# A change to a kernel

A Trainium2 kernel in Tile. Each change is traced through the code before it is run; then its result is given, and at the end why.

## The inputs

From the reference program:

~~~python
D_MODEL = 1024
BATCH = 1
SEQ = 2048
DEPTH = 1
DEC_BATCH = 1
DEC_SEQ = 1024
PAST_LEN = 128
CONV_WIDTH = 512
CONV_KERNEL = 31
N_HEADS = 4
HEAD_DIM = 64
V_DIM = 2 * HEAD_DIM
ATTN_WIDTH = N_HEADS * V_DIM
QK_WIDTH = N_HEADS * 2 * HEAD_DIM
ROPE_THETA = 10000.0
Q_BLOCK = 128
ALPHA = (2.0 * DEPTH) ** 0.25
BETA = (8.0 * DEPTH) ** -0.25
LN_EPS = 1e-5
SPLIT_SIZES = (CONV_WIDTH, CONV_WIDTH, CONV_WIDTH,
               QK_WIDTH, QK_WIDTH, ATTN_WIDTH,
               ATTN_WIDTH,
               D_MODEL, D_MODEL)
IN_WIDTH = sum(SPLIT_SIZES)
SPLIT_POINTS = tuple(int(v) for v in np.cumsum(SPLIT_SIZES)[:-1])
kernel_name = "hybrid_conformer_diffattn_encoder"
_first_inputs = setup_inputs
_narrow_inputs = setup_inputs
~~~

The reference program's inputs, by name, type and shape:

~~~text
x_prompt: float32 [1, 2048, 1024]
x_sample: float32 [1, 1024, 1024]
w_in: float32 [1, 1024, 5632]
b_in: float32 [1, 5632]
conv_dw: float32 [1, 31, 512]
conv_dw_b: float32 [1, 512]
conv_ln_g: float32 [1, 512]
conv_ln_b: float32 [1, 512]
w_conv_proj: float32 [1, 512, 1024]
b_conv_proj: float32 [1, 1024]
lam_q1: float32 [1, 64]
lam_k1: float32 [1, 64]
lam_q2: float32 [1, 64]
lam_k2: float32 [1, 64]
subln_g: float32 [1, 128]
w_attn_o: float32 [1, 512, 1024]
w_out: float32 [1, 1024, 1024]
b_out: float32 [1, 1024]
ln_g: float32 [1, 1024]
ln_b: float32 [1, 1024]
~~~

## The kernel

This version passes the check below.

~~~python
import math
from collections import defaultdict
from contextlib import ExitStack
import numpy as np
import concourse.bass as bass
import concourse.tile as tile
from concourse import mybir
from concourse._compat import with_exitstack
F32 = mybir.dt.float32
F32R = mybir.dt.float32r
AF = mybir.ActivationFunctionType
ALU = mybir.AluOpType
PSUM = bass.MemoryType.PSUM
DRAM = bass.MemoryType.DRAM
P = 128
DM = 1024
KT = DM // P
CW = 512
CT = CW // P
TAPS = 31
HALO = (TAPS - 1) // 2
NH = 4
HD = 64
TB = 1024
LENS = (2048, 1024)
LAM_INIT = 0.8 - 0.6 * math.exp(-0.3 * 0)
ALPHA = 2.0 ** 0.25
EPS = 1e-5
SCALE = 1.0 / math.sqrt(HD)
KAPPA = 2.0 ** -11
LAGS = (6, 4)
NE = 8
NST = NH * sum(LENS) // P
ROOT_MAX = 1.8446742e19
GLU_A, GLU_B, CGATE, Q, K, V, AGATE, MCONV, MATTN = 0, 2, 4, 6, 8, 10, 12, 14, 18
@with_exitstack
def encoder_kernel(ctx: ExitStack, tc: tile.TileContext, t: dict):
    nc = tc.nc
    const = ctx.enter_context(tc.tile_pool(name="const", bufs=1))
    dram = ctx.enter_context(tc.tile_pool(name="dram", bufs=1, space=DRAM))
    def cload(name, shape, src=None):
        s = const.tile(shape, F32, name=name)
        nc.sync.dma_start(s, t[name] if src is None else src)
        return s
    bin_sb = cload("b_in_cols", [P, 44])
    dw_sb = cload("conv_dw", [P, CT, TAPS])
    cvec = cload("conv_vecs", [P, 3, CT])
    bcp = cload("b_conv_proj", [P, KT])
    subg = cload("subln_g", [P, 1])
    ident = cload("ident", [P, P])
    lamv = cload("lam", [P, 4, HD], bass.AP(
        tensor=t["lam"].tensor, offset=t["lam"].offset, ap=[[0, P], [HD, 4], [1, HD]]))
    ones_c = const.tile([P, P], F32, name="ones_c")
    nc.vector.memset(ones_c, 1.0 / CW)
    ones1 = const.tile([P, P], F32, name="ones1")
    nc.vector.memset(ones1, 1.0)
    ones_r = const.tile([P, P], F32R, name="ones_r")
    nc.vector.tensor_copy(ones_r, ones1)
    eps_t = const.tile([P, 1], F32, name="eps_t")
    nc.vector.memset(eps_t, EPS)
    zeros = const.tile([P, HALO], F32, name="zeros")
    nc.vector.memset(zeros, 0.0)
    lprod = const.tile([P, 2, HD], F32, name="lprod")
    nc.vector.tensor_mul(lprod, lamv[:, 0:4:2, :], lamv[:, 1:4:2, :])
    lsum = const.tile([P, 2], F32, name="lsum")
    nc.vector.reduce_sum(lsum, lprod, axis=mybir.AxisListType.X)
    nc.vector.tensor_scalar_min(lsum, lsum, 85.0)
    lexp = const.tile([P, 2], F32, name="lexp")
    nc.scalar.activation(lexp, lsum, AF.Exp)
    neglam = const.tile([P, 1], F32, name="neglam")
    nc.vector.tensor_sub(neglam, lexp[:, 1:2], lexp[:, 0:1])
    nc.vector.tensor_scalar_add(neglam, neglam, -LAM_INIT)
    nc.vector.tensor_scalar(neglam, neglam, 1e30, -1e30, op0=ALU.min, op1=ALU.max)
    lscale = const.tile([P, 1], F32, name="lscale")
    nc.vector.tensor_scalar(lscale, neglam, -1.0, 1.0, op0=ALU.mult, op1=ALU.max)
    nc.vector.tensor_max(lscale, lscale, neglam)
    nc.vector.reciprocal(lscale, lscale)
    kscale = const.tile([P, 1], F32, name="kscale")
    nc.vector.tensor_scalar_mul(kscale, lscale, KAPPA)
    thr = const.tile([P, 1], F32, name="thr")
    nc.vector.tensor_scalar_mul(thr, lscale, ROOT_MAX)
    nc.vector.tensor_mul(thr, thr, thr)
    epsl = const.tile([P, 1], F32, name="epsl")
    nc.vector.tensor_scalar_mul(epsl, lscale, math.sqrt(EPS))
    nc.vector.tensor_mul(epsl, epsl, epsl)
    nc.vector.tensor_scalar_max(epsl, epsl, 1e-35)
    gsub = const.tile([P, 1], F32, name="gsub")
    nc.vector.tensor_scalar_mul(gsub, subg, 1.0 - LAM_INIT)
    qd, kd, vd, sd, ud, cgd, agd, mcd, mad, ogd = ([] for _ in range(10))
    for g, L in enumerate(LENS):
        qd.append([dram.tile([2, P, L], F32, name=f"qd{g}_{h}") for h in range(NH)])
        kd.append([dram.tile([2, P, L], F32, name=f"kd{g}_{h}") for h in range(NH)])
        vd.append(dram.tile([2, L // P, P, CW], F32, name=f"vd{g}"))
        sd.append([dram.tile([P, L], F32, name=f"sd{g}_{i}") for i in range(CT)])
        ud.append([dram.tile([P, L + 2 * HALO], F32, name=f"ud{g}_{i}") for i in range(CT)])
        cgd.append([dram.tile([P, L], F32, name=f"cgd{g}_{i}") for i in range(CT)])
        agd.append([dram.tile([P, L], F32, name=f"agd{g}_{i}") for i in range(CT)])
        mcd.append([dram.tile([P, L], F32, name=f"mcd{g}_{i}") for i in range(KT)])
        mad.append([dram.tile([P, L], F32, name=f"mad{g}_{i}") for i in range(KT)])
        ogd.append([dram.tile([P, L], F32, name=f"ogd{g}_{i}") for i in range(NH)])
    def split(pool, tag, src, shape, bufs, lo_engine=None):
        hi = pool.tile(shape, F32R, name=tag + "h", bufs=bufs)
        lo = pool.tile(shape, F32R, name=tag + "l", bufs=bufs)
        nc.scalar.activation(hi, src, AF.Copy)
        (lo_engine or nc.vector).tensor_sub(lo, src, hi.bitcast(F32))
        return hi, lo
    def mm3(ps, a, b, first, last):
        (ah, al), (bh, bl) = a, b
        nc.tensor.matmul(ps, ah, bh, start=first, stop=False)
        nc.tensor.matmul(ps, al, bh, start=False, stop=False)
        nc.tensor.matmul(ps, ah, bl, start=False, stop=last)
    with ExitStack() as st:
        pool = lambda **k: st.enter_context(tc.tile_pool(reuse_waits="tile", **k))
        xp = pool(name="a_x", bufs=9)
        wp = pool(name="a_w", bufs=2)
        ev = pool(name="a_ev", bufs=2)
        psA = pool(name="a_ps", bufs=7, space=PSUM)
        psB = pool(name="a_ps2", bufs=1, space=PSUM)
        bv = ev.tile([P, CW], F32, name="bv", bufs=1)
        nc.sync.dma_start(bv, bass.AP(tensor=t["b_v"].tensor, offset=t["b_v"].offset, ap=[[0, P], [1, CW]]))
        def load_raw(src):
            raw = ev.tile([P, TB], F32, name="raw", bufs=4)
            nc.sync.dma_start(raw, src)
            return raw
        def load_w(c):
            hi = wp.tile([P, KT, 256], F32R, name="wh")
            lo = wp.tile([P, KT, 256], F32R, name="wl")
            for i in range(2):
                raw = load_raw(t["w_in"][c, :, 4 * i:4 * i + 4])
                ph, pl = hi[:, 4 * i:4 * i + 4], lo[:, 4 * i:4 * i + 4]
                raw = raw.rearrange("p (k f) -> p k f", f=256)
                nc.scalar.activation(ph, raw, AF.Copy)
                nc.gpsimd.tensor_sub(pl, raw, ph.bitcast(F32))
            return hi, lo
        def conv_chunk(g, n):
            t0 = n * 512
            acc = ev.tile([P, CT, 512], F32, name="acc", bufs=1)
            us = []
            for c in range(CT):
                u = ev.tile([P, 512 + 2 * HALO], F32, name="uc", bufs=3)
                nc.sync.dma_start(u, ud[g][c][:, t0:t0 + 512 + 2 * HALO])
                for k in range(TAPS):
                    src = u[:, k:k + 512]
                    if k == 0:
                        nc.vector.tensor_scalar(acc[:, c], src, dw_sb[:, c, 0:1], cvec[:, 0, c:c + 1],
                                                op0=ALU.mult, op1=ALU.add)
                    else:
                        nc.vector.scalar_tensor_tensor(acc[:, c], src, dw_sb[:, c, k:k + 1], acc[:, c],
                                                       op0=ALU.mult, op1=ALU.add)
                    yield
            sm = ev.tile([P, 512], F32, name="cvtmp", bufs=4)
            nc.gpsimd.tensor_add(sm, acc[:, 0], acc[:, 1])
            sm2 = ev.tile([P, 512], F32, name="cvtmp", bufs=4)
            nc.gpsimd.tensor_add(sm2, acc[:, 2], acc[:, 3])
            nc.gpsimd.tensor_add(sm, sm, sm2)
            yield
            mean = psB.tile([P, 512], F32, name="psB")
            nc.tensor.matmul(mean, ones_c, sm, start=True, stop=True)
            for c in range(CT):
                nc.vector.tensor_sub(acc[:, c], acc[:, c], mean)
                yield
            for c in range(CT):
                s = ev.tile([P, 512], F32, name="cvsq", bufs=2)
                nc.scalar.activation(s, acc[:, c], AF.Square)
                if c == 0:
                    q2 = s
                else:
                    nc.gpsimd.tensor_add(s, q2, s)
                    q2 = s
            yield
            var = psB.tile([P, 512], F32, name="psB")
            nc.tensor.matmul(var, ones_c, q2, start=True, stop=True)
            sd_ = ev.tile([P, 512], F32, name="cvtmp", bufs=4)
            nc.scalar.activation(sd_, var, AF.Sqrt, bias=eps_t)
            rs = ev.tile([P, 512], F32, name="cvtmp", bufs=4)
            nc.vector.reciprocal(rs, sd_)
            for _ in range(5):
                yield
            for c in range(CT):
                nc.vector.tensor_mul(acc[:, c], acc[:, c], rs)
                sg = ev.tile([P, 512], F32, name="cvsq", bufs=2)
                nc.scalar.activation(sg, acc[:, c], AF.Sigmoid, bias=cvec[:, 2, c:c + 1], scale=cvec[:, 1, c:c + 1])
                nc.vector.tensor_scalar(acc[:, c], acc[:, c], cvec[:, 1, c:c + 1], cvec[:, 2, c:c + 1],
                                        op0=ALU.mult, op1=ALU.add)
                nc.gpsimd.tensor_mul(acc[:, c], acc[:, c], sg)
                nc.sync.dma_start(sd[g][c][:, t0:t0 + 512], acc[:, c])
                yield
        convs = []
        def pump(n):
            while n and convs:
                if next(convs[0], "end") == "end":
                    convs.pop(0)
                else:
                    n -= 1
        order = []
        for i in range(2):
            order += [GLU_B + i, GLU_A + i]
        order += [K, K + 1, Q, Q + 1, V, V + 1, CGATE, CGATE + 1, AGATE, AGATE + 1]
        order += list(range(MCONV, MCONV + 4)) + list(range(MATTN, MATTN + 4))
        def etile(name="ev", shape=(P, 512), bufs=9, dt=F32):
            return ev.tile(list(shape), dt, name=name, bufs=bufs)
        def esplit(src):
            hi, lo = etile(dt=F32R), etile(dt=F32R)
            nc.scalar.activation(hi, src, AF.Copy)
            nc.vector.tensor_sub(lo, src, hi.bitcast(F32))
            return hi.bitcast(F32), lo.bitcast(F32)
        class Block:
            pass
        def evac(B, c, j, n, ps):
            g, f = B.g, 2 * c + j
            bias = bin_sb[:, f:f + 1]
            r0 = n * 512
            t0 = B.b * TB + r0
            if c in (GLU_B, GLU_B + 1):
                s = etile("glub", bufs=4)
                nc.scalar.activation(s, ps, AF.Sigmoid, bias=bias)
                B.glub[j, n] = s
            elif c in (GLU_A, GLU_A + 1):
                s = B.glub[j, n]
                nc.vector.scalar_tensor_tensor(s, ps, bias, s, op0=ALU.add, op1=ALU.mult)
                nc.sync.dma_start(ud[g][2 * (c - GLU_A) + j][:, HALO + t0:HALO + t0 + 512], s)
            elif c in (CGATE, CGATE + 1, AGATE, AGATE + 1):
                s, s2 = etile(), etile()
                nc.scalar.activation(s, ps, AF.Sigmoid, bias=bias)
                nc.vector.scalar_tensor_tensor(s2, ps, bias, s, op0=ALU.add, op1=ALU.mult)
                dst = cgd if c < AGATE else agd
                i = 2 * (c - (CGATE if c < AGATE else AGATE)) + j
                nc.sync.dma_start(dst[g][i][:, t0:t0 + 512], s2)
            elif c >= MCONV:
                s = etile()
                nc.scalar.activation(s, ps, AF.Sigmoid, bias=bias)
                dst, i = (mcd, 2 * (c - MCONV) + j) if c < MATTN else (mad, 2 * (c - MATTN) + j)
                nc.sync.dma_start(dst[g][i][:, t0:t0 + 512], s)
            else:
                h = 2 * (c - (Q if c < K else K)) + j
                q, sw, qc = etile(), etile(), etile()
                nc.scalar.activation(q, ps, AF.Identity, bias=bias)
                nc.vector.scalar_tensor_tensor(qc, ps, bias, B.cos[:, r0:r0 + 512], op0=ALU.add, op1=ALU.mult)
                for a in range(4):
                    d = a ^ 1
                    nc.sync.dma_start(sw[d * 32:(d + 1) * 32], q[a * 32:(a + 1) * 32])
                nc.gpsimd.tensor_mul(sw, sw, B.sin[:, r0:r0 + 512])
                nc.gpsimd.tensor_add(qc, qc, sw)
                qh, ql = esplit(qc)
                dst = qd if c < K else kd
                nc.sync.dma_start(dst[g][h][0, :, t0:t0 + 512], qh)
                nc.sync.dma_start(dst[g][h][1, :, t0:t0 + 512], ql)
        def evac_v(B, c, tt, ps):
            o = (c - V) * 256
            vt, vh, vl = (etile("v", (P, 256), 6, d) for d in (F32, F32R, F32R))
            nc.vector.tensor_add(vt, ps, bv[:, o:o + 256])
            nc.scalar.activation(vh, vt, AF.Copy)
            nc.vector.tensor_sub(vl, vt, vh.bitcast(F32))
            nc.sync.dma_start(vd[B.g][0, B.b * 8 + tt, :, o:o + 256], vh.bitcast(F32))
            nc.sync.dma_start(vd[B.g][1, B.b * 8 + tt, :, o:o + 256], vl.bitcast(F32))
        def load_x(bi, k, raw):
            hi = xp.tile([P, TB], F32R, name="xh")
            lo = xp.tile([P, TB], F32R, name="xl")
            nc.scalar.activation(hi, raw, AF.Copy)
            nc.vector.tensor_sub(lo, raw, hi.bitcast(F32))
            return hi, lo
        def start_block(bi):
            B = Block()
            B.bi, (B.g, B.b) = bi, blocks[bi]
            B.xs, B.glub = [], {}
            L = LENS[B.g]
            p0 = B.b * TB
            B.cos, B.sin = etile("cos", (P, TB), 1), etile("sin", (P, TB), 1)
            nc.sync.dma_start(B.cos, t["cos"][:, p0:p0 + TB])
            nc.sync.dma_start(B.sin, t["sin"][:, p0:p0 + TB])
            if B.b == 0:
                for c in range(CT):
                    nc.sync.dma_start(ud[B.g][c][:, 0:HALO], zeros)
                    nc.sync.dma_start(ud[B.g][c][:, HALO + L:], zeros)
            return B
        blocks = [(0, 0), (0, 1), (1, 0)]
        seq = [(bi, c) for bi in range(len(blocks)) for c in order]
        B = start_block(0)
        ws = [load_w(seq[0][1])]
        for k in range(KT):
            B.xs.append(load_x(0, k, load_raw(t["xT"][0, :, k, :])))
        for si, (bi, c) in enumerate(seq):
            w = ws.pop(0)
            last, first = c == order[-1], c == order[0]
            if si + 1 < len(seq):
                ws.append(load_w(seq[si + 1][1]))
            rate = 3 if bi == 0 else 5
            mm = lambda ps, j, n, k: mm3(ps, [wx[:, k, j * P:(j + 1) * P] for wx in w],
                                         [xx[:, n * 512:(n + 1) * 512] for xx in B.xs[k]], k == 0, k == KT - 1)
            jn = [(j, n) for j in range(2) for n in range(2)]
            if c in (V, V + 1):
                for tt in range(TB // P):
                    ps = psA.tile([P, 512], F32, name="psA")
                    for k in range(KT):
                        mm3(ps[:, :256], [xx[:, tt * P:(tt + 1) * P] for xx in B.xs[k]],
                            [wx[:, k] for wx in w], k == 0, k == KT - 1)
                    evac_v(B, c, tt, ps[:, :256])
                    pump(rate // 2)
            elif last or first:
                nxt = []
                raws = [load_raw(t["xT"][bi + 1, :, k, :]) for k in range(2)] if last and bi + 1 < len(blocks) else []
                pss = {x: psA.tile([P, 512], F32, name="psA") for x in jn}
                for k in range(KT):
                    for j, n in jn:
                        mm(pss[j, n], j, n, k)
                    if raws:
                        nxt.append(load_x(bi + 1, k, raws[k]))
                        if k + 2 < KT:
                            raws.append(load_raw(t["xT"][bi + 1, :, k + 2, :]))
                for j, n in jn:
                    evac(B, c, j, n, pss[j, n])
                pump(4 * rate)
                if nxt:
                    B = start_block(bi + 1)
                    B.xs = nxt
            else:
                for j, n in jn:
                    ps = psA.tile([P, 512], F32, name="psA")
                    for k in range(KT):
                        mm(ps, j, n, k)
                    evac(B, c, j, n, ps)
                    pump(rate)
            if c == GLU_A + 1:
                todo = [0, 1] if B.g else ([0] if B.b == 0 else [1, 2, 3])
                convs += [conv_chunk(B.g, n) for n in todo]
        pump(10 ** 6)
    stats = const.tile([P, 2, NST], F32, name="stats")
    col0 = [h * LENS[0] // P for h in range(NH)], [NH * LENS[0] // P + h * LENS[1] // P for h in range(NH)]
    with ExitStack() as st:
        pool = lambda **k: st.enter_context(tc.tile_pool(reuse_waits="tile", **k))
        kvp = pool(name="b_kv", bufs=2)
        ep = pool(name="b_e", bufs=NE)
        ap_ = pool(name="b_at", bufs=3)
        sm = pool(name="b_sm", bufs=4)
        psS = pool(name="b_s", bufs=2, space=PSUM)
        psT = pool(name="b_t", bufs=2, space=PSUM)
        psO = pool(name="b_o", bufs=2, space=PSUM)
        def load_kv(g, h):
            L = LENS[g]
            km, vv = [], []
            for c in range(2):
                kk = kvp.tile([P, 2048], F32R, name="km", bufs=4)
                for i in range(2):
                    nc.sync.dma_start(kk.bitcast(F32)[i * HD:(i + 1) * HD, :L], kd[g][h][i, c * HD:(c + 1) * HD, :])
                km.append(kk)
            for i in range(2):
                vx = kvp.tile([P, 16, P], F32R, name="vv", bufs=4)
                nc.sync.dma_start(vx.bitcast(F32)[:, :L // P, :],
                                  vd[g][i, :, :, h * P:(h + 1) * P].rearrange("t p e -> p t e"))
                vv.append(vx)
            return km, vv
        class Pair:
            def __init__(self, g, h, qp):
                self.g, self.h, self.qp, self.L = g, h, qp, LENS[g]
                self.steps, self.lag = self.L // 256, LAGS[g]
                self.at, self.e, self.mx = 10 ** 6, {}, {}
                self.col = col0[g][h] + 2 * qp
            def load(self, kv):
                self.km, self.vv = kv
                self.qt = []
                for c in range(2):
                    for i in range(2):
                        qq = kvp.tile([P, 256], F32R, name=f"qq{c}{i}", bufs=2)
                        for r in range(2):
                            nc.sync.dma_start(qq.bitcast(F32)[r * HD:(r + 1) * HD, :],
                                              qd[self.g][self.h][i, c * HD:(c + 1) * HD, self.qp * 256:self.qp * 256 + 256])
                        self.qt.append(qq)
        def score(p, j, c, hf):
            if hf == 0:
                p.e[j, c] = ep.tile([P, 2048], F32, name="e")
                p.mx[j, c] = sm.tile([P, 2], F32, name="mx")
            mx = p.mx[j, c]
            s = psS.tile([P, 1024], F32, name="s")
            for n in range(2):
                k0 = hf * 1024 + n * 512
                for i in range(2):
                    nc.tensor.matmul(s[:, n * 512:(n + 1) * 512], p.qt[2 * c + i][:, j * P:(j + 1) * P],
                                     p.km[c][:, k0:k0 + 512], start=i == 0, stop=i == 1)
            nc.vector.tensor_scalar(p.e[j, c][:, hf * 1024:(hf + 1) * 1024], s, -SCALE,
                                    mx[:, hf - 1:hf] if hf else None, op0=ALU.mult, op1=ALU.min,
                                    accum_out=mx[:, hf:hf + 1])
        def soften(p, j, c):
            nh = p.L // 1024
            e = p.e[j, c][:, :p.L]
            if c == 0:
                sc = stats[:, 1, p.col + j:p.col + j + 1]
            else:
                sc = sm.tile([P, 1], F32, name="ssum")
            nc.scalar.activation(e, e, AF.Exp, bias=p.mx[j, c][:, nh - 1:nh], scale=-1.0, accum_out=sc)
            return sc
        def combine(p, j, sc):
            e, e0 = p.e[j, 1][:, :p.L], p.e[j, 0][:, :p.L]
            cc = sm.tile([P, 1], F32, name="cc")
            nc.vector.reciprocal(cc, sc)
            nc.gpsimd.tensor_mul(cc, cc, stats[:, 1, p.col + j:p.col + j + 1])
            nc.gpsimd.tensor_scalar(e, e, cc, neglam, op0=ALU.mult, op1=ALU.mult)
            nc.gpsimd.tensor_add(e0, e0, e)
        def turn(p, kg):
            tp = psT.tile([P, 2, 256], F32, name="tp")
            for i in range(2):
                for j in range(2):
                    kt = kg * 2 + i
                    nc.tensor.transpose(tp[:, i, j * P:(j + 1) * P], p.e[j, 0][:, kt * P:(kt + 1) * P], ident)
            ah = ap_.tile([P, 2, 256], F32R, name="ah")
            nc.scalar.activation(ah, tp, AF.Copy)
            return tp, ah
        def rest(tp, ah):
            al = ap_.tile([P, 2, 256], F32R, name="al")
            nc.vector.tensor_sub(al, tp, ah.bitcast(F32))
            return al
        def product(p, kg, ah, al):
            if kg == 0:
                p.ops = psO.tile([P, 512], F32, name="ops")
            for i in range(2):
                kt = kg * 2 + i
                mm3(p.ops[:, :256], (p.vv[0][:, kt], p.vv[1][:, kt]), (ah[:, i], al[:, i]), kt == 0, kt == p.L // P - 1)
        def squares(p):
            ot = sm.tile([P, 256], F32, name="ot", bufs=2)
            nc.scalar.activation(ot, p.ops[:, :256], AF.Copy)
            nc.sync.dma_start(ogd[p.g][p.h][:, p.qp * 256:p.qp * 256 + 256], ot)
            sq = sm.tile([P, 256], F32, name="sq", bufs=2)
            nc.scalar.activation(sq, ot, AF.Square, scale=kscale)
            return sq
        def sums(p, sq):
            for j in range(2):
                nc.tensor.matmul(p.ops[:, 256 + j:257 + j], sq[:, j * P:(j + 1) * P], ones1[:, 0:1], start=True, stop=True)
            nc.vector.tensor_copy(stats[:, 0, p.col:p.col + 2], p.ops[:, 256:258])
        pairs = [Pair(g, h, qp) for g in range(2) for h in range(NH) for qp in range(LENS[g] // 256)]
        todo, ready = [], []
        for p in pairs:
            todo += [(p, j, c, hf) for j in range(2) for c in range(2) for hf in range(p.L // 1024)]
            ready += [(p, i) for i in range(p.steps)]
        eng = mybir.EngineType
        with tc.manual_schedule(engines={eng.PE, eng.DVE, eng.Activation, eng.Pool}):
            now, kv, before, live = 0, {}, None, [0]
            pairs[0].load(load_kv(0, 0))
            for x in pairs[:1]:
                kv[x.g, x.h] = (x.km, x.vv)
            early, mid, late = defaultdict(list), defaultdict(list), defaultdict(list)
            while todo or ready or before or max(late, default=0) > now:
                now += 1
                for f in early.pop(now, ()):
                    f()
                if todo and (todo[0][3] or live[0] < NE):
                    p, j, c, hf = todo.pop(0)
                    live[0] += hf == 0
                    if (j, c, hf) == (0, 0, 0):
                        nxt = pairs.index(p) + 1
                        if nxt < len(pairs):
                            x = pairs[nxt]
                            if (x.g, x.h) not in kv:
                                kv[x.g, x.h] = load_kv(x.g, x.h)
                            x.load(kv[x.g, x.h])
                    score(p, j, c, hf)
                    if (j, c, hf) == (1, 1, p.L // 1024 - 1):
                        p.at = now + p.lag
                    if hf == p.L // 1024 - 1:
                        def f(p=p, j=j, c=c, now=now):
                            sc = soften(p, j, c)
                            if c == 1:
                                def f():
                                    combine(p, j, sc)
                                    live[0] -= 1
                                early[now + 2].append(f)
                        mid[now + 1].append(f)
                for again in range(2):
                    cur = None
                    if ready and ready[0][0].at + ready[0][1] <= now:
                        w, kg = ready.pop(0)
                        cur = w, kg, *turn(w, kg)
                        live[0] -= kg == w.steps - 1 and 2
                    if not again:
                        for f in mid.pop(now, ()):
                            f()
                    if before:
                        product(*before)
                        w, kg = before[:2]
                        if kg == w.steps - 1:
                            sq = squares(w)
                            late[now + 1].append(lambda w=w, sq=sq: sums(w, sq))
                    before = cur and (cur[0], cur[1], cur[3], rest(*cur[2:]))
                    if not (ready and ready[0][0].at + ready[0][1] < now):
                        break
                for f in late.pop(now, ()):
                    f()
    s0, s1 = stats[:, 0], stats[:, 1]
    nc.vector.reciprocal(s1, s1)
    for _ in range(2):
        nc.vector.scalar_tensor_tensor(s0, s1, 1.0 / KAPPA, s0, op0=ALU.mult, op1=ALU.mult)
    rr = const.tile([P, NST], F32, name="rr")
    nc.vector.tensor_scalar(rr, s0, 1.0 / P, epsl, op0=ALU.mult, op1=ALU.add)
    nc.vector.reciprocal(rr, rr)
    nc.vector.tensor_scalar(s0, s0, thr, lscale, op0=ALU.is_le, op1=ALU.mult)
    nc.vector.tensor_mul(s1, s1, s0)
    nc.scalar.activation(rr, rr, AF.Sqrt)
    nc.vector.tensor_mul(rr, rr, s1)
    rrh = const.tile([P, NST], F32R, name="rrh")
    nc.vector.tensor_copy(rrh, rr)
    nc.vector.tensor_sub(rr, rr, rrh.bitcast(F32))
    with ExitStack() as st:
        wr = st.enter_context(tc.tile_pool(name="c_w", bufs=1))
        io = st.enter_context(tc.tile_pool(name="c_io", bufs=2))
        mp = st.enter_context(tc.tile_pool(name="c_m", bufs=1))
        psY = st.enter_context(tc.tile_pool(name="c_y", bufs=4, space=PSUM))
        psZ = st.enter_context(tc.tile_pool(name="c_z", bufs=4, space=PSUM))
        def load_res(name, nk):
            hi = wr.tile([P, nk, DM], F32R, name=name + "_h")
            lo = wr.tile([P, nk, DM], F32R, name=name + "_l")
            for k in range(nk):
                raw = io.tile([P, DM], F32, name="xr", bufs=5)
                nc.sync.dma_start(raw, t[name][:, k, :])
                nc.scalar.activation(hi[:, k], raw, AF.Copy)
                nc.gpsimd.tensor_sub(lo[:, k], raw, hi[:, k].bitcast(F32))
            return hi, lo
        def bload(name):
            s = wr.tile([P, DM], F32, name=name + "_b")
            nc.sync.dma_start(s, bass.AP(tensor=t[name].tensor, offset=t[name].offset, ap=[[0, P], [1, DM]]))
            return s
        wc = load_res("w_conv_proj", CT)
        wo = load_res("w_attn_o", NH)
        bo, lg, lb = bload("b_out"), bload("ln_g"), bload("ln_b")
        for g, L in enumerate(LENS):
            for b in range(L // 512):
                t0 = b * 512
                uh, og = [], []
                for i in range(CT):
                    for d1, d2, dst, tg in ((sd, cgd, uh, "u"), (ogd, agd, og, "o")):
                        x1 = io.tile([P, 512], F32, name="x1")
                        nc.sync.dma_start(x1, d1[g][i][:, t0:t0 + 512])
                        x2 = io.tile([P, 512], F32, name="x2")
                        nc.sync.dma_start(x2, d2[g][i][:, t0:t0 + 512])
                        if tg == "u":
                            nc.vector.tensor_mul(x1, x1, x2)
                        else:
                            rb = psZ.tile([P, 512], F32, name="z")
                            for n, r in enumerate((rrh.bitcast(F32), rr)):
                                dg = io.tile([P, 4, P], F32R, name="dg")
                                for j in range(4):
                                    qi = col0[g][i] + 4 * b + j
                                    nc.gpsimd.tensor_scalar(dg[:, j], ident, r[:, qi:qi + 1], 0.0, op0=ALU.mult, op1=ALU.add)
                                nc.tensor.matmul(rb, ones_r, dg.rearrange("p a b -> p (a b)"), start=n == 0, stop=n == 1)
                            nc.vector.scalar_tensor_tensor(x1, x1, gsub, x2, op0=ALU.mult, op1=ALU.mult)
                            nc.vector.tensor_mul(x1, x1, rb)
                        dst.append(split(mp, tg, x1, [P, 512], 4))
                mg = []
                for f in range(KT):
                    yc = psY.tile([P, 512], F32, name="y")
                    for k in range(CT):
                        mm3(yc, (wc[0][:, k, f * P:(f + 1) * P], wc[1][:, k, f * P:(f + 1) * P]), uh[k],
                            k == 0, k == CT - 1)
                    ya = psY.tile([P, 512], F32, name="y")
                    for k in range(NH):
                        mm3(ya, (wo[0][:, k, f * P:(f + 1) * P], wo[1][:, k, f * P:(f + 1) * P]), og[k],
                            k == 0, k == NH - 1)
                    mc = io.tile([P, 512], F32, name="mc")
                    nc.sync.dma_start(mc, mcd[g][f][:, t0:t0 + 512])
                    ma = io.tile([P, 512], F32, name="ma")
                    nc.sync.dma_start(ma, mad[g][f][:, t0:t0 + 512])
                    nc.vector.scalar_tensor_tensor(mc, yc, bcp[:, f:f + 1], mc, op0=ALU.add, op1=ALU.mult)
                    nc.vector.tensor_mul(ma, ya, ma)
                    nc.gpsimd.tensor_add(mc, mc, ma)
                    mg.append(split(mp, "m", mc, [P, 512], KT + 1))
                xrs, bsts = [], []
                for tt in range(4):
                    r0 = (0 if g == 0 else LENS[0]) + t0 + tt * P
                    xr = io.tile([P, DM], F32, name="xr", bufs=5)
                    nc.sync.dma_start(xr, t["x"][r0:r0 + P, :])
                    nc.vector.scalar_tensor_tensor(xr, xr, ALPHA, bo, op0=ALU.mult, op1=ALU.add)
                    xrs.append(xr)
                    bsts.append(io.tile([P, 2, 6], F32, name="bst", bufs=5))
                for n in range(2):
                    zs = [psZ.tile([P, 512], F32, name="z") for _ in range(4)]
                    for k in range(KT):
                        raw = io.tile([P, 512], F32, name="zraw")
                        nc.sync.dma_start(raw, t["w_out"][:, k, n * 512:(n + 1) * 512])
                        wzt = split(io, "z", raw, [P, 512], 3, nc.gpsimd)
                        mh, ml = mg[k]
                        for tt in range(4):
                            mm3(zs[tt], (mh[:, tt * P:(tt + 1) * P], ml[:, tt * P:(tt + 1) * P]), wzt, k == 0, k == KT - 1)
                    for tt in range(4):
                        xr = xrs[tt]
                        nc.vector.tensor_add(xr[:, n * 512:(n + 1) * 512], xr[:, n * 512:(n + 1) * 512], zs[tt])
                        nc.vector.bn_stats(bsts[tt][:, n], xr[:, n * 512:(n + 1) * 512])
                for tt in range(4):
                    xr, bst = xrs[tt], bsts[tt]
                    mv = io.tile([P, 4], F32, name="mv")
                    nc.vector.bn_aggr(mv[:, 0:2], bst)
                    nc.scalar.activation(mv[:, 2:3], mv[:, 1:2], AF.Sqrt, bias=eps_t)
                    nc.vector.reciprocal(mv[:, 2:3], mv[:, 2:3])
                    nc.vector.scalar_tensor_tensor(mv[:, 3:4], mv[:, 0:1], -1.0, mv[:, 2:3], op0=ALU.mult, op1=ALU.mult)
                    nc.scalar.activation(xr, xr, AF.Identity, bias=mv[:, 3:4], scale=mv[:, 2:3])
                    nc.vector.tensor_mul(xr, xr, lg)
                    nc.vector.tensor_add(xr, xr, lb)
                    nc.sync.dma_start(t["y"][g][t0 + tt * P:t0 + (tt + 1) * P, :], xr)
def _rope_tables():
    pos = np.arange(2048, dtype=np.float32)
    inv = (np.float32(1.0) / np.power(np.float32(10000.0), np.arange(0, HD, 2, dtype=np.float32) / np.float32(HD)))
    ang = (pos[None, :] * inv.astype(np.float32)[:, None]).astype(np.float32)
    c, s = np.cos(ang), np.sin(ang)
    cos = np.concatenate([c, c, c, c], axis=0)
    sin = np.concatenate([-s, s, -s, s], axis=0)
    return np.ascontiguousarray(cos, np.float32), np.ascontiguousarray(sin, np.float32)
def kernel(x_prompt, x_sample, w_in, b_in, conv_dw, conv_dw_b, conv_ln_g, conv_ln_b, w_conv_proj, b_conv_proj,
           lam_q1, lam_k1, lam_q2, lam_k2, subln_g, w_attn_o, w_out, b_out, ln_g, ln_b):
    import concourse.bacc as _bacc
    from concourse.bass_utils import run_bass_kernel_spmd as _run
    f = lambda a: np.ascontiguousarray(np.asarray(a))
    x = np.concatenate([f(x_prompt)[0], f(x_sample)[0]], axis=0)
    cos, sin = _rope_tables()
    cols = lambda v: v.reshape(-1, P).T
    host = {
        "xT": x.reshape(3, TB, KT, P).transpose(0, 3, 2, 1),
        "x": x,
        "w_in": f(w_in)[0].reshape(KT, P, 22, 256).transpose(2, 1, 0, 3),
        "b_in_cols": cols(f(b_in)[0]),
        "b_v": f(b_in)[0][2560:3072].reshape(1, CW),
        "conv_dw": f(conv_dw)[0].T.reshape(CT, P, TAPS).transpose(1, 0, 2),
        "conv_vecs": np.stack([cols(f(v)[0]) for v in (conv_dw_b, conv_ln_g, conv_ln_b)], axis=1),
        "w_conv_proj": f(w_conv_proj)[0].reshape(CT, P, DM).transpose(1, 0, 2),
        "b_conv_proj": cols(f(b_conv_proj)[0]),
        "lam": np.concatenate([f(lam_q1), f(lam_k1), f(lam_q2), f(lam_k2)], axis=0).reshape(1, 4, HD),
        "subln_g": f(subln_g)[0].reshape(P, 1),
        "w_attn_o": f(w_attn_o)[0].reshape(NH, P, DM).transpose(1, 0, 2),
        "w_out": f(w_out)[0].reshape(KT, P, DM).transpose(1, 0, 2),
        "b_out": f(b_out), "ln_g": f(ln_g), "ln_b": f(ln_b),
        "cos": cos, "sin": sin, "ident": np.eye(P, dtype=np.float32),
    }
    nc = _bacc.Bacc("TRN2", target_bir_lowering=False, num_devices=1)
    arrays, t = {}, {}
    for name, a in host.items():
        a = np.ascontiguousarray(a)
        arrays["in_" + name] = a
        t[name] = nc.dram_tensor("in_" + name, a.shape, mybir.dt.from_np(a.dtype), kind="ExternalInput").ap()
    t["y"] = [nc.dram_tensor(f"out_{g}", (L, DM), F32, kind="ExternalOutput").ap() for g, L in enumerate(LENS)]
    with tile.TileContext(nc) as tc:
        encoder_kernel(tc, t)
    r = _run(nc, [arrays], core_ids=[0])
    return tuple(r.results[0][f"out_{g}"].reshape(1, L, DM) for g, L in enumerate(LENS))
~~~

## The check

Each version is built for the chip and then run in the instruction-level simulator with its race detector on. The run must end, and the outputs must be finite and agree with the reference within bounds. A version can fail by a data race, a semaphore race, a deadlock, NaN or inf, wrong values, a read of memory that it has not written, or a refusal by the build. The simulator fills memory that was never written with NaN and refuses most reads of bytes that still belong to an earlier tile. Tile gives a tile its slot at its first write; tiles of one tag take their slots in the order in which the code first writes them, while other ready work may be reordered; a deadlock over slots is found when the kernel is built. The race detector takes semaphore waits and drains, with what follows from them, as order. Queue order serves between TensorE's matmuls and transposes, except in the row-tile case below; on another engine it does not order a compute instruction's write after an earlier compute instruction's read, whatever the distance. It also counts as data races, when nothing orders them, two engines on one PSUM bank and 32-partition quadrant, reads included; two matmuls from different row tiles of one tiling mode into one bank and quadrant; and two Pool instructions in which different Q7 cores both read or both write the same 16 partitions, the cores being counted from each operand's start partition. A wait on an engine's compute instruction covers its earlier compute instructions. Most reads of SBUF or PSUM bytes last written under another tensor's name are refused, padding included.

## Change 1, to the kernel above

~~~diff
--- before.py
+++ after.py
@@ -28,7 +28,7 @@
 EPS = 1e-5
 SCALE = 1.0 / math.sqrt(HD)
 KAPPA = 2.0 ** -11
-LAGS = (6, 4)
+LAGS = (7, 5)
 NE = 8
 NST = NH * sum(LENS) // P
 ROOT_MAX = 1.8446742e19
@@ -367,7 +367,9 @@
                         self.qt.append(qq)
         def score(p, j, c, hf):
             if hf == 0:
-                p.e[j, c] = ep.tile([P, 2048], F32, name="e")
+                if c == 0 or p.L == 2048:
+                    p.tile = ep.tile([P, 2048], F32, name="e")
+                p.e[j, c] = p.tile[:, c * p.L % 2048:][:, :p.L]
                 p.mx[j, c] = sm.tile([P, 2], F32, name="mx")
             mx = p.mx[j, c]
             s = psS.tile([P, 1024], F32, name="s")
@@ -381,7 +383,7 @@
                                     accum_out=mx[:, hf:hf + 1])
         def soften(p, j, c):
             nh = p.L // 1024
-            e = p.e[j, c][:, :p.L]
+            e = p.e[j, c]
             if c == 0:
                 sc = stats[:, 1, p.col + j:p.col + j + 1]
             else:
@@ -389,7 +391,7 @@
             nc.scalar.activation(e, e, AF.Exp, bias=p.mx[j, c][:, nh - 1:nh], scale=-1.0, accum_out=sc)
             return sc
         def combine(p, j, sc):
-            e, e0 = p.e[j, 1][:, :p.L], p.e[j, 0][:, :p.L]
+            e, e0 = p.e[j, 1], p.e[j, 0]
             cc = sm.tile([P, 1], F32, name="cc")
             nc.vector.reciprocal(cc, sc)
             nc.gpsimd.tensor_mul(cc, cc, stats[:, 1, p.col + j:p.col + j + 1])
@@ -443,7 +445,7 @@
                     f()
                 if todo and (todo[0][3] or live[0] < NE):
                     p, j, c, hf = todo.pop(0)
-                    live[0] += hf == 0
+                    live[0] += hf == 0 and (c == 0 or p.L == 2048)
                     if (j, c, hf) == (0, 0, 0):
                         nxt = pairs.index(p) + 1
                         if nxt < len(pairs):
@@ -460,8 +462,8 @@
                             if c == 1:
                                 def f():
                                     combine(p, j, sc)
-                                    live[0] -= 1
-                                early[now + 2].append(f)
+                                    live[0] -= p.L == 2048
+                                late[now + 2].append(f)
                         mid[now + 1].append(f)
                 for again in range(2):
                     cur = None
@@ -476,8 +478,10 @@
                         product(*before)
                         w, kg = before[:2]
                         if kg == w.steps - 1:
-                            sq = squares(w)
-                            late[now + 1].append(lambda w=w, sq=sq: sums(w, sq))
+                            def f(w=w, now=now):
+                                sq = squares(w)
+                                late[now + 3].append(lambda: sums(w, sq))
+                            mid[now + 1].append(f)
                     before = cur and (cur[0], cur[1], cur[3], rest(*cur[2:]))
                     if not (ready and ready[0][0].at + ready[0][1] < now):
                         break
@@ -532,7 +536,7 @@
                         if tg == "u":
                             nc.vector.tensor_mul(x1, x1, x2)
                         else:
-                            rb = psZ.tile([P, 512], F32, name="z")
+                            rb = psY.tile([P, 512], F32, name="y")
                             for n, r in enumerate((rrh.bitcast(F32), rr)):
                                 dg = io.tile([P, 4, P], F32R, name="dg")
                                 for j in range(4):
~~~

### Trace

1. The hunks, in order.
 - `LAGS = (7, 5)`: a pair's first `turn` moves one tick later.
 - `score`: at L=1024 one `e` tile (`ep`, 8 slots) holds c=0 and c=1; at L=2048 there is still one tile each.
 - `soften` and `combine`: views replace the old slices.
 - `live[0]` counts a tile only where one is allocated.
 - `combine` moves from `early` to `late[now + 2]`; `live` drops there only for L=2048.
 - `squares` moves to `mid[T+1]` and `sums` to `late[T+3]`, T being the tick of the last product. This touches `psO` (tag `ops`, 2 slots), `sq`, `ot` and `stats`.
 - `rb` moves from `psZ` tag `z` to `psY` tag `y` (4 slots).

2. View arithmetic. `c * p.L % 2048` parses as `(c*L) % 2048`. At L=2048 it gives 0 for both c; at L=1024 it gives 0 and 1024. With `[:, :p.L]` this covers 0:1024 and 1024:2048 of one 2048-wide tile. `p.tile` is set at c=0 of each j, and c=1 follows directly in `todo`, so the right tile is used. The bounds hold.

3. Does `combine` still precede the transposes? With the pair's last score at tick s, `soften` is at mid s+1 and `combine` at late s+2. The first `turn` is at s+7 (L=2048) or s+5 (L=1024). Both are later, so `turn` reads the combined e0.

4. `live` over one 2048 pair started at tick t. Tiles are taken at t, t+2, t+4 and t+6. The e1 tiles go at late t+5 and t+9, and the e0 tiles at the last turn, t+21. With pairs 8 ticks apart the count peaks at 7, so scoring never stalls in group 0. A 1024 pair takes 2 and returns 2 at its last turn, so the counts balance. The guard also blocks c=1 at L=1024 when live is 8, which delays scoring, but older complete pairs drain it.

5. `sq` and `ot` have 2 slots. A pair has at least 4 steps and a tick runs at most 2 products, so T values are at least 2 apart. `squares` of the third pair is at T+5 or later, after `sums` of the first at T+3. No `sq` overrun arises. `ops` lives longer, from product 0 to `sums`, and needs its own walk.

6. `ops` in steady 2048 running. Products end at T, the next pair's run T+1 to T+8, and the third pair's first is at T+9. `sums` of the first is at T+3. Two slots suffice.

7. Question: does the catch-up at the change to L=1024 keep within two `ops` tiles? Let X be the last 2048 pair, scored at ticks 0..7, and W the one before. `X.at` = 14, so X turns at 14..21. W turned up to 13 and its last product is at 14, so its `sums` is at late 17.
 - Y1 (first 1024 pair) is scored at 8..11, so at = 16. Y2 is scored at 12..15, so at = 20.
 - Live: 5 before tick 8, 6 at 8, 5 after late 9, then 6 at 10, 7 at 12, 5 when W ends at 13, 6 at 14, 7 at 16, 8 at 18. Y3's last score therefore waits until 22. That does not touch Y1 or Y2.

8. Turns and products from tick 21.
 - Tick 21, first trip: turn X7, product X6. The head is Y1 step 0 and 16 < 21, so the second trip runs: turn Y1-0, product X7. So T_X = 21, `squares(X)` is in mid[22], and `sums(X)` goes to late[24].
 - Tick 22: turn Y1-1, `squares(X)`, product Y1-0 (takes the second `ops` slot). 18 < 22, so again: turn Y1-2, product Y1-1.
 - Tick 23: turn Y1-3, product Y1-2. 20 < 23, so again: turn Y2-0, product Y1-3. T_Y1 = 23, with `sums(Y1)` due at late[26].
 - Tick 24, first trip: turn Y2-1, `squares(Y1)`, then `product` for Y2-0, with `if kg == 0: p.ops = psO.tile(...)`. `late.pop(24)` runs only after this loop.

9. At tick 24 both `ops` slots are held: X's until `sums(X)`, whose matmuls write `p.ops[:, 256 + j:...]` and whose `tensor_copy` reads it, and Y1's until tick 26. The matmul of Y2-0 is the first write of a third tile and needs X's slot. `sums(X)` is issued after it on the same TensorE queue. The PE is among the engines of `tc.manual_schedule(...)`, so the written order is taken as its order. The PSUM page of the Trainium skill says matmuls start and complete in program order, so the later `sums` matmul cannot overtake. The Y2-0 matmul waits on a release that stands behind it: a cycle.

10. Is this new? Under the earlier code `sums` was at late[T+1], so it preceded any third pair's first product by at least a tick, as a pair needs at least two ticks of products. The shift to T+3 removes that margin.

11. The end of the loop. The condition is `while todo or ready or before or max(late, default=0) > now`; it does not look at `mid`. The last 1024 pairs run one step a tick: live peaks at 6 there, and `at` values are 4 apart. With the final at = A, the last product is at A+4 and the previous pair's `sums` at late[A+3]. At the end of A+4 `late` is empty and `before` is None, so the loop exits with `squares` pending in mid[A+5]. The last pair's `ogd[1][3][:, 768:1024]` and `stats[:, 0, 94:96]` are never written, yet the `s0` operations read all 96 columns. That is a second fault: a read of unwritten memory once the kernel runs.

12. `rb` on tag `y`: each `rb` has two matmuls and one `tensor_mul` reader before the next use. The `yc`/`ya` tiles are also read in order, so 4 slots suffice. `psZ` only loses users.

13. Ranking. The `ops` cycle at the group change is fixed by the written order and would be found when the kernel is built. The dropped final `squares`/`sums` would show only in simulation. The forecast is a deadlock over the two `psO` slots; should the builder not hold PE to the written order, the unwritten `stats` columns would be met instead.

Verdict before the run: it deadlocks (chance of passing: 2 in 100).

### Result

The version deadlocked.

~~~text
DeadlockException: Deadlock detected!
Tile km_18830 (needed by I-18831, InstDMACopy from kernel.py::344) is waiting for a slot of tag 'km' (without tag= or offset=, a tile's tag is its name) of pool 'b_kv' (bufs=4); all of that tag's slots are held by km_17624, km_17627, km_18294, km_18297.
Tile qq00_18455 (needed by I-18456, InstDMACopy from kernel.py::365) is waiting for a slot of tag 'qq00' (without tag= or offset=, a tile's tag is its name) of pool 'b_kv' (bufs=2); all of that tag's slots are held by qq00_18092, qq00_18304.
Tile qq01_18458 (needed by I-18459, InstDMACopy from kernel.py::365) is waiting for a slot of tag 'qq01' (without tag= or offset=, a tile's tag is its name) of pool 'b_kv' (bufs=2); all of that tag's slots are held by qq01_18095, qq01_18307.
Tile qq10_18461 (needed by I-18462, InstDMACopy from kernel.py::365) is waiting for a slot of tag 'qq10' (without tag= or offset=, a tile's tag is its name) of pool 'b_kv' (bufs=2); all of that tag's slots are held by qq10_18098, qq10_18310.
Tile qq11_18464 (needed by I-18465, InstDMACopy from kernel.py::365) is waiting for a slot of tag 'qq11' (without tag= or offset=, a tile's tag is its name) of pool 'b_kv' (bufs=2); all of that tag's slots are held by qq11_18101, qq11_18313.
Tile vv_18836 (needed by I-18837, InstDMACopy from kernel.py::348) is waiting for a slot of tag 'vv' (without tag= or offset=, a tile's tag is its name) of pool 'b_kv' (bufs=4); all of that tag's slots are held by vv_17630, vv_17632, vv_18300, vv_18302.
Tile ops_18376 (needed by I-18377, InstMatmult from kernel.py::109) is waiting for a slot of tag 'ops' (without tag= or offset=, a tile's tag is its name) of pool 'b_o' (bufs=2); all of that tag's slots are held by ops_18078, ops_18270.
If the tiles on a line above must be live at the same time, raise bufs= for their tag or give some of them another tag.
  line 639, in kernel: with tile.TileContext(nc) as tc:
~~~

## Trying a fix

Steps 8 and 9 found this fault: `ops_18376` is the third `psO` tile, kept out by `ops_18078` and `ops_18270`, and the `km`, `vv` and `qq` waits follow. `late[now + 3]` set it off. `sums` must precede tick 24; step 11's dropped tail needs `mid` in the loop condition.

~~~diff
--- before.py
+++ after.py
@@ -440,5 +440,5 @@
                 kv[x.g, x.h] = (x.km, x.vv)
             early, mid, late = defaultdict(list), defaultdict(list), defaultdict(list)
-            while todo or ready or before or max(late, default=0) > now:
+            while todo or ready or before or mid or max(late, default=0) > now:
                 now += 1
                 for f in early.pop(now, ()):
@@ -481,5 +481,5 @@
                             def f(w=w, now=now):
                                 sq = squares(w)
-                                late[now + 3].append(lambda: sums(w, sq))
+                                late[now + 2].append(lambda: sums(w, sq))
                             mid[now + 1].append(f)
                     before = cur and (cur[0], cur[1], cur[3], rest(*cur[2:]))
~~~

`sums(X)` now stands at the end of tick 23, ahead of Y2-0's product at tick 24; elsewhere the third pair comes later. At the end a pending `mid` entry runs one tick after the last product, and its `late` entry keeps the loop for one more, so all 96 columns are written. The margin at the group change is only one tick, and a hidden fault in the shared `e` tiles or `rb` would show now; neither looks likely. Chance of passing: 88 in 100.

The patched version passed the check.

The pass confirms that `sums` at `late[now + 2]` ends the deadlock; no run tested `mid` in the loop condition alone, so that half rests on the count, and the patched version was not run on a chip. The patch cures the order itself. It gives up one of the ticks that the change put before `sums`. A third `psO` slot was no alternative, as the three PSUM pools already fill eight banks.

## Why change 1 failed

The message shows the third `ops` tile without a slot while both are held. The code gives the other half: under `tc.manual_schedule` with PE listed, a release that needs a matmul written behind the waiting matmul cannot come first. Before the change `sums` stood at `late[T+1]`, ahead of any third pair's product, and `squares` ran in the tick of the last product, so the loop condition had no need of `mid`. A deferred call runs only if the condition keeps the loop going.

On a chip. The build stops while the instructions are being ordered, so no program exists and nothing reaches a chip.

The trace in hindsight. Steps 7 to 9 decided it, and the recount gives the same ticks.

Step 9 took the written PE order under `manual_schedule` as binding; the deadlock agrees with that.

Step 11's second fault stands in the code, but the build stopped first, so no run showed it. The patched version does not have it: its loop condition also tests `mid`.

To carry over. When a change delays the last use of a pooled tile in a hand-ordered loop, check that it still stands before the first write of the tile that needs the same slot (here, for `ops` with its two slots, two tiles later). Count where the two come closest, here in the catch-up at the switch from long to short pairs. Also check that the loop condition covers every queue that now holds deferred work.
